# A change to a kernel

A Trainium2 kernel in Tile. Each change is traced through the code before it is run; then its result is given, and at the end why.

## The inputs

From the reference program:

~~~python
D_MODEL = 1024
BATCH = 1
SEQ = 512
DEPTH = 1
D_MIX = D_MODEL
D_RET = D_MIX // 2
D_POOL = D_MIX - D_RET
RET_HEADS = 8
RET_HEAD_DIM = D_RET // RET_HEADS
RET_CHUNK = 128
ROPE_BASE = 10000.0
POOL_WINDOWS = (2, 4, 8, 16)
POOL_GROUPS = len(POOL_WINDOWS)
POOL_GROUP_DIM = D_POOL // POOL_GROUPS
D_IN_PROJ = 4 * D_RET + D_POOL
N_EXPERTS = 32
TOP_K = 4
D_EXPERT = D_MODEL
SWIGLU_LIMIT = 7.0
SWIGLU_ALPHA = 1.702
PLE_DIM = 256
NORM_EPS = 1e-5
GN_EPS = 1e-5
CHUNK = 64
ROPE_THETA = 10000.0
RMS_EPS = 1e-6
NEG_INF = -1e30
A_HEADS = 8
A_HEAD_DIM = 64
A_WIDTH = A_HEADS * A_HEAD_DIM
IDX_HEADS = 8
IDX_DIM = 64
IDX_ROPE_DIM = 32
TOPK_MAX = 256
SPARSE_Q_BLOCK = 32
B_HEADS = 8
B_NOPE_DIM = 64
B_ROPE_DIM = 32
B_QK_DIM = B_NOPE_DIM + B_ROPE_DIM
B_V_DIM = 64
B_WIDTH = B_HEADS * B_V_DIM
Q_LORA = 384
KV_LORA = 256
DENSE_Q_BLOCK = 128
D_MIX_2 = A_WIDTH + B_WIDTH
_drawn_inputs = setup_inputs
def setup_inputs(seed=0):
    out = dict(first_inputs(seed))
    for name, value in second_inputs(seed + 1).items():
        if name != "x":
            out[name + "_2"] = value
    return out
def setup_inputs(seed=0):
    import zlib
    import numpy as np
    out = dict(_drawn_inputs(seed))
    spreads = {}
    factors = {'expert_b_gate_up': 5.548,
     'expert_b_down': 6.203,
     'norm_ple_w': 8.0,
     'norm_gain_2': 6.672,
     'a_q_norm_2': 8.0,
     'a_k_norm_2': 8.0,
     'b_q_latent_norm_2': 8.0,
     'b_kv_latent_norm_2': 8.0,
     'b_q_norm_2': 8.0,
     'b_k_norm_2': 8.0}
    for name, (base, spread) in spreads.items():
        noise = np.random.default_rng([zlib.crc32(name.encode()), seed]).standard_normal(out[name].shape)
        drawn = base * np.exp(spread * noise) if base else spread * noise
        out[name] = __import__('jax').numpy.asarray(drawn.astype(out[name].dtype))
    for name, factor in factors.items():
        out[name] = (out[name] * factor).astype(out[name].dtype)
    return out
~~~

## The kernel

This version passes the check below. Parts that the changes do not touch are left out, as marked.

~~~python
import math
from contextlib import ExitStack
import numpy as np
import concourse.bass as bass
import concourse.tile as tile
from concourse import mybir
F32 = mybir.dt.float32
F32R = mybir.dt.float32r
BF16 = mybir.dt.bfloat16
I32 = mybir.dt.int32
U32 = mybir.dt.uint32
AF = mybir.ActivationFunctionType
ALU = mybir.AluOpType
AX = mybir.AxisListType
S = 512
D = 1024
NE = 32
TOPK = 4
CAP = 96
FEW = 64
LESS = [i >= 2 and (i % 2 == 0 or i == 31) for i in range(NE)]
NT = 4
# ... lines 23 to 25 left out
BATCHES = {0: 2, 2: 2, 4: 4, 8: 8, 16: 8, 24: 8}
# ... lines 27 to 35 left out
def const_tables():
# ... lines 37 to 72 left out
    late = ("ident", "hneg", "mq", "mk")
    cols, parts, o = {}, ([], []), [0, 0]
# ... lines 75 to 85 left out
    for gi, w in enumerate((2, 4, 8, 16)):
# ... lines 87 to 95 left out
    tabs = []
    for d in (64, 32):
        half = d // 2
# ... lines 99 to 104 left out
class Kern:
# ... lines 106 to 109 left out
        self.ne = NE
# ... lines 111 to 113 left out
    def next(self, ring):
        ring.append(ring.pop(0))
        return ring[-1]
    def wchunk(self, src, k, n, dst=None, **kw):
        return self.split(self.load(src, k, n), k, n, dst, **kw)
    def load(self, src, k, n, parts=1):
        raw = self.next(self.wr).tile([128, k, n], F32, tag="wr", name="wr")
        for i in range(0, k, k // parts):
            self.nc.sync.dma_start(raw[:, i:i + k // parts], src[:, i:i + k // parts])
        return raw
    def split(self, raw, k, n, dst=None, parts=1, after=None):
        nc = self.nc
        if dst is None:
            pool = self.next(self.wh)
            dst = (pool.tile([128, k, n], F32R, tag="wh", name="wh"), pool.tile([128, k, n], F32R, tag="wl", name="wl"))
        hi, lo = dst
        if after is not None:
            nc.vector.tensor_copy(hi[:, 0, 0:1], after)
        for i in range(0, k, k // parts):
            sl = slice(i, i + k // parts)
            nc.scalar.activation(hi[:, sl], raw[:, sl], AF.Copy)
            nc.vector.tensor_tensor(out=lo[:, sl], in0=raw[:, sl], in1=hi[:, sl].bitcast(F32), op=ALU.subtract)
        return hi, lo
    def mm3(self, out, a, b, first, last):
        mm = self.nc.tensor.matmul
        mm(out, a[0], b[0], start=first, stop=False)
        mm(out, a[1], b[0], start=False, stop=False)
        mm(out, a[0], b[1], start=False, stop=last)
# ... lines 142 to 169 left out
    def transpose4(self, src, i0=0, n=4, m=128, pool=None):
        ps = (pool or self.tr).tile([128, n, m], F32, tag="tr", name="tr")
        for j in range(n):
            self.nc.tensor.transpose(ps[:, j, :], src[0:m, (i0 + j) * 128:(i0 + j + 1) * 128], self.c["ident"][0:m, 0:m])
        return ps
    def turn_in(self, src, dst, t, m=128, pool=None):
        sl = slice(t * 128, t * 128 + m)
        for j in range(2):
            self.split_in(self.transpose4(src, 4 * j, m=m, pool=pool), dst[j], sl)
    def split_in(self, ps, dst, sl):
        dh, dl = dst
        self.nc.scalar.activation(dh[:, :, sl], ps, AF.Copy)
        self.nc.vector.tensor_tensor(out=dl[:, :, sl], in0=ps, in1=dh[:, :, sl].bitcast(F32), op=ALU.subtract)
    def halves(self, pool, name):
        d = [(pool.tile([128, 4, S], F32R, tag=f"xh{j}", name=name + "h"), pool.tile([128, 4, S], F32R, tag=f"xl{j}", name=name + "l"))
# ... lines 185 to 188 left out
    def tok(self, t):
        return slice(t * 128, t * 128 + 128)
    def wsrc(self, w, k0, nk, n0, n):
        return w[k0 * 128:(k0 + nk) * 128, n0:n0 + n].rearrange("(k p) n -> p k n", p=128)
    def linear(self, w, n0, n, acts, epilogue, kt=8, by_tile=False, raw=None, then=None):
# ... lines 194 to 201 left out
        for pair in ((0, 1), (2, 3)):
            ps = {t: self.mm.tile([128, 512], F32, tag="mm", name="mm") for t in pair}
            for c0 in range(0, kt, ck):
                if c0 not in res:
                    res[c0] = self.split(raw[c0], ck, n, parts=2) if raw else self.wchunk(self.wsrc(w, c0, ck, n0, n), ck, n)
                hi, lo = res[c0]
                for t in pair:
                    for kk in range(ck):
                        k = c0 + kk
                        self.mm3(ps[t][:, 0:n], (ah[k][:, self.tok(t)], al[k][:, self.tok(t)]), (hi[:, kk, :], lo[:, kk, :]),
# ... lines 212 to 215 left out
            if then is not None:
                then()
                then = None
    def step(self):
        for f in list(self.fills):
            f[2] += f[1]
            while f[2] >= 1:
                f[2] -= 1
                if next(f[0], self) is self:
                    self.fills.remove(f)
                    break
    def fill(self, gen, rate):
        self.fills.append([gen, rate, 0.0])
        return self.fills[-1]
    def drain(self, gen=None):
        for f in list(self.fills):
            if gen is None or f[0] is gen:
                for _ in f[0]:
                    pass
                self.fills.remove(f)
    def resident(self, w, slots, **kw):
        return [[self.wchunk(self.wsrc(w, 4 * c, 4, n0, 512), 4, 512, slots[2 * i + c], **kw) for c in range(2)]
                for i, n0 in enumerate((0, 512))]
    def by_tile(self, res, acts, sl, order=(0, 1)):
        ah, al = acts
        out = []
        for half in res:
            ps = self.mm.tile([128, 512], F32, tag="mm", name="mm")
            for c in order:
                hi, lo = half[c]
                for kk in range(4):
                    k = 4 * c + kk
                    self.mm3(ps, (ah[k][:, sl], al[k][:, sl]), (hi[:, kk, :], lo[:, kk, :]),
                             c == order[0] and kk == 0, c == order[1] and kk == 3)
                self.step()
            out.append(ps)
# ... lines 252 to 254 left out
    def run(self):
        tc, nc, I = self.tc, self.nc, self.I
        with ExitStack() as g:
            self.con = g.enter_context(tc.tile_pool(name="con", bufs=1))
            self.dr = g.enter_context(tc.tile_pool(name="dr", bufs=1, space=bass.MemoryType.DRAM))
            self.h = self.con.tile([128, NT, D], F32, name="h")
            self.hn_d = self.dr.tile([S, D], F32, name="hn_d")
            self.y_d = self.dr.tile([S, D], F32, name="y_d")
            self.x2_d = self.dr.tile([S, D], F32, name="x2_d")
            wr = g.enter_context(tc.tile_pool(name="wr", bufs=2))
            wh = g.enter_context(tc.tile_pool(name="wh", bufs=2))
            with ExitStack() as a:
                wr2 = a.enter_context(tc.tile_pool(name="wr2", bufs=3))
                self.wr = [wr2, wr, wr2, wr, wr2]
                self.wh = [wh] * 2
                self.rp = a.enter_context(tc.tile_pool(name="rp", bufs=1))
                self.junk = self.rp.tile([128, D], BF16, name="junk")
                with ExitStack() as f:
# ... lines 273 to 279 stand in the diff
            with ExitStack() as f:
                self.back(f)
    def psum(self, f, name, mm, tr, **more):
        PS = bass.MemoryType.PSUM
        self.mm = f.enter_context(self.tc.tile_pool(name="mm" + name, bufs=mm, space=PS))
        self.tr = f.enter_context(self.tc.tile_pool(name="tr" + name, bufs=tr, space=PS))
    def angles(self, P):
        nc, I, c = self.nc, self.I, self.c
        pi32 = P.tile([128, NT], I32, name="pi32")
        nc.sync.dma_start(pi32, I["positions"].rearrange("b (t p) -> p (b t)", p=128))
# ... lines 290 to 299 left out
        nc.vector.tensor_tensor(out=kf, in0=kf, in1=kh, op=ALU.subtract)
        rem, parts = 2 * math.pi, []
        for _ in range(3):
            e = math.floor(math.log2(rem)) - 10
            q = math.floor(rem / 2.0 ** e) * 2.0 ** e
            parts.append(q)
            rem -= q
        parts.append(rem)
        for q in parts:
# ... lines 309 to 317 left out
    def rotate(self, o, x, cos, sin, T):
        nc = self.nc
        h, half = x.shape[1], x.shape[3]
# ... lines 321 to 323 left out
        nc.vector.tensor_tensor(out=o[:, :, 0, :], in0=o[:, :, 0, :], in1=t[:, :, 1, :], op=ALU.subtract)
        nc.vector.tensor_tensor(out=o[:, :, 1, :], in0=o[:, :, 1, :], in1=t[:, :, 0, :], op=ALU.add)
    def front(self, f):
        tc, nc, I = self.tc, self.nc, self.I
        self.psum(f, "f", 4, 4)
        P = f.enter_context(tc.tile_pool(name="fs", bufs=1))
        B8 = f.enter_context(tc.tile_pool(name="f8", bufs=4))
        A = f.enter_context(tc.tile_pool(name="fp", bufs=1))
        T2 = f.enter_context(tc.tile_pool(name="f2", bufs=2))
        T4 = f.enter_context(tc.tile_pool(name="f4", bufs=5))
# ... lines 334 to 336 left out
        ps = self.tr.tile([128, 512], F32, tag="tr", name="tr")
# ... lines 338 to 341 left out
        xs = [T4.tile([128, D], F32, tag="t4", name="xt") for _ in range(NT)]
        gain = T4.tile([128, D], F32, tag="t4", name="g_mix")
        first, last = slice(0, 512), slice(512, D)
# ... lines 345 to 358 left out
        for t in (2, 3):
            x_in(t, slice(0, D))
# ... lines 361 to 363 left out
        xd, acts = self.halves(A, "x")
        sq = P.tile([128, 2, NT], F32, name="sq")
        for half, ts in ((0, (0, 1)), (1, (0, 1)), (0, (2, 3)), (1, (2, 3))):
            o = (first, last)[half]
            for t in ts:
# ... lines 369 to 371 left out
                self.split_in(self.transpose4(x0, 4 * half), xd[half], self.tok(t))
        nc.vector.tensor_tensor(out=sq[:, 0], in0=sq[:, 0], in1=sq[:, 1], op=ALU.add)
        rn = self.rsqrt(sq[:, 0], NT, P, 1e-5, 1.0 / D)
# ... lines 375 to 381 left out
        qT = B8.tile([128, 4, S], F32, tag="b8", name="qT")
        kT = B8.tile([128, 4, S], F32, tag="b8", name="kT")
        u = self.h[:, :, 0:512]
        def rope(dst, is_k):
            def ep(t, ps):
# ... lines 387 to 391 left out
                tp = self.transpose4(flat)
                nc.scalar.activation(dst[:, :, self.tok(t)], tp, AF.Copy)
# ... lines 394 to 397 left out
        def keep(dst):
            def ep(t, ps):
                nc.scalar.activation(dst[:, t, :], ps, AF.Copy, scale=rn[:, t:t + 1])
# ... lines 401 to 405 left out
        ys = []
        def retain():
            st = {}
            for n in range(1, NT):
                ps = self.tr.tile([128, 4, 128], F32, tag="tr", name="tr")
# ... lines 411 to 420 left out
                yield
            for n in range(NT):
                tl = self.tok(n)
                sc = T4.tile([128, 2, 4, 128], F32, tag="t4", name="sc")
                pss = [self.tr.tile([128, 4, 128], F32, tag="tr", name="tr") for _ in range(2)]
                for hp in range(4):
                    for par in range(2):
                        rows = slice(64 * par, 64 * par + 64)
                        nc.tensor.matmul(pss[par][:, hp, :], kT[rows, hp, tl], qT[rows, hp, tl], start=True, stop=True)
                yield
                for par in range(2):
                    nc.vector.tensor_tensor(out=sc[:, par], in0=pss[par], in1=decay[:, par], op=ALU.mult)
                yps = self.tr.tile([128, 8, 64], F32, tag="tr", name="tr")
# ... lines 434 to 453 left out
                nc.vector.tensor_reduce(out=va, in_=sq, op=ALU.add, axis=AX.X)
# ... lines 455 to 457 left out
                ys.append(self.h[:, n, 512:1024])
                yield
        cd, cat = self.halves(A, "c")
        def pool_mix():
            band = B8.tile([128, 3, 4, 128], F32, tag="b8", name="band")
            nc.sync.dma_start(band, I["c_band"].rearrange("p (a b m) -> p a b m", a=3, b=4))
            pooled = B8.tile([128, 4, S], F32, tag="b8", name="pooled")
            for gi in range(4):
                ps = self.tr.tile([128, 4, 128], F32, tag="tr", name="tr")
                cl = self.tok(gi)
                for t in range(NT):
                    if t:
                        nc.tensor.matmul(ps[:, t, :], u[:, t - 1, cl], band[:, 2, gi, :], start=True, stop=False)
                    nc.tensor.matmul(ps[:, t, :], u[:, t, cl], band[:, 1 if t else 0, gi, :], start=(t == 0), stop=True)
                yield
                nc.scalar.activation(pooled[:, gi, :], ps.rearrange("p a b -> p (a b)"), AF.Copy)
# ... lines 474 to 478 left out
            for gi in range(4):
                ps = self.tr.tile([128, 512], F32, tag="tr", name="tr")
                nc.tensor.matmul(ps, wp[:, gi, :], pooled[:, gi, :], start=True, stop=True)
                yield
                nc.scalar.activation(ch[:, gi, :], ps, AF.Copy, scale=psc[:, gi:gi + 1])
                nc.vector.scalar_tensor_tensor(out=cl[:, gi, :], in0=ps, scalar=psc[:, gi:gi + 1], in1=ch[:, gi, :].bitcast(F32),
                                               op0=ALU.mult, op1=ALU.subtract)
        def silu(t, ps):
            gg = T2.tile([128, 512], F32, tag="v2", name="gg")
            nc.scalar.activation(gg, ps, AF.Silu, scale=rn[:, t:t + 1])
            nc.vector.tensor_tensor(out=ys[t], in0=ys[t], in1=gg, op=ALU.mult)
            self.split_in(self.transpose4(ys[t]), cd[1], self.tok(t))
# ... lines 491 to 493 left out
        nc.scalar.activation(T2.tile([128, 512], F32, tag="v2", name="early")[:, 0:1], ys[3][:, 0:1], AF.Silu)
# ... lines 495 to 497 left out
        own = [(B8.tile([128, 4, 512], F32R, tag="b8", name="woh"), B8.tile([128, 4, 512], F32R, tag="b8", name="wol")) for _ in range(2)]
# ... lines 499 to 502 left out
        R = f.enter_context(tc.tile_pool(name="fr", bufs=2))
        hT = [T4.tile([128, 8, 128], F32, tag="t4", name="hT") for _ in range(NT)]
        s2 = [[R.tile([128, 1], F32, tag=f"rs{t}{j}", name="rs", bufs=1) for j in range(2)] for t in range(NT)]
        def turned(t, half):
            o = slice(512 * half, 512 * half + 512)
            yield
            ps = self.transpose4(self.h[:, t, :], 4 * half)
            nc.scalar.activation(hT[t][:, 4 * half:4 * half + 4, :], ps, AF.Copy)
            self.sumsq(self.h[:, t, o], s2[t][half])
            yield
            if half:
                nc.scalar.dma_start(self.y_d[self.tok(t), :], self.h[:, t, :])
                yield from self.router(t, hT[t], s2[t], hg[t], R)
        hg = {}
        def gained(t, half):
            o = slice(512 * half, 512 * half + 512)
            hg[t] = hg.get(t, []) + [T2.tile([128, 512], F32, tag="rt1", name="hg")]
            nc.gpsimd.tensor_tensor(out=hg[t][half], in0=self.h[:, t, o], in1=self.rgain[:, o], op=ALU.mult)
        for t in range(NT):
            for half in range(2):
                o = slice(512 * half, 512 * half + 512)
# ... lines 524 to 528 left out
                self.fill(turned(t, half), 2.0)
        self.drain()
    def router_setup(self, T4):
        nc, I, c, C = self.nc, self.I, self.c, self.rp
        self.rgain = self.bcast_row(T4, I["norm_moe_w"], D, "g_moe", tag="t4")
# ... lines 534 to 548 left out
    def router(self, t, hT, s2, hg, T):
# ... lines 550 to 553 left out
        rs = self.rsqrt(ss, 1, T, 1e-5, 1.0 / D)
        for j in range(2):
            nc.scalar.activation(hg[j], hg[j], AF.Copy, scale=rs)
            nc.scalar.dma_start(self.hn_d[self.tok(t), 512 * j:512 * j + 512], hg[j])
        lp = self.tr.tile([128, 512], F32, tag="tr", name="tr")
        for k in range(8):
            nc.tensor.matmul(lp[:, 0:NE], hT[:, k, :], rw[:, k, :], start=(k == 0), stop=(k == 7))
        yield
# ... lines 562 to 572 left out
        gs = T.tile([128, 1], F32, tag="gs", name="gs")
        nc.scalar.activation(ge, tv[:, 0:4], AF.Exp, bias=nm, accum_out=gs)
        nc.vector.reciprocal(gs, gs)
        nc.vector.tensor_scalar(ge, ge, gs, None, op0=ALU.mult)
# ... lines 577 to 580 left out
        nc.vector.tensor_reduce(out=mk, in_=eq, op=ALU.add, axis=AX.X)
# ... lines 582 to 584 left out
        nc.vector.tensor_reduce(out=G[:, t, :], in_=eg, op=ALU.add, axis=AX.X)
        yield
        pp = self.tr.tile([128, 512], F32, tag="tr", name="tr")
        for a in range(t + 1):
            nc.tensor.matmul(pp[:, 0:NE], bf["before" if a == t else "ones"], mask[:, a, :], start=(a == 0), stop=(a == t))
# ... lines 590 to 592 left out
    def tokens(self, cols, n):
        tok = self.c["tok"].rearrange("p (a t) -> p a t", a=2)
        for t in range(NT):
            self.nc.gpsimd.tensor_copy(cols[:, t, :, 0:2], tok[:, :, t][:, None, :].to_broadcast([128, n, 2]))
    def gates(self, G, cols, n, T):
        nc = self.nc
        res = T.tile([128, NT, n], F32, tag=f"res{n}", name="res", bufs=1)
        nc.vector.tensor_copy(cols[:, :, :, 2], G)
        nc.vector.tensor_tensor(out=res, in0=G, in1=cols[:, :, :, 2], op=ALU.subtract)
        nc.vector.tensor_copy(cols[:, :, :, 3], res)
# ... lines 603 to 617 stand in the diff
                    nc.vector.tensor_scalar(oh.rearrange("p (k m) -> p k m", k=k), row, at, None, op0=ALU.is_equal)
# ... lines 619 to 624 stand in the diff
        z = T.tile([128, n], F32, tag="sz", name="sz")
        gi = T.tile([128, n], I32, tag=pre + "gi", name="gi")
        gt = T.tile([128, n], F32, tag=pre + "gt", name="gt")
        nc.vector.scalar_tensor_tensor(out=v, in0=tb[:, :, 0], scalar=16.0, in1=tb[:, :, 1], op0=ALU.mult, op1=ALU.add)
        nc.vector.tensor_scalar(z, v, 0.0, c["far"], op0=ALU.is_equal, op1=ALU.mult)
        nc.vector.scalar_tensor_tensor(out=v, in0=v, scalar=-1.0, in1=z, op0=ALU.add, op1=ALU.add)
# ... lines 631 to 637 stand in the diff
        for t in range(NT):
            nc.tensor.matmul(cp[:, 0:NE], self.bf["ones"], self.mask[:, t, :], start=(t == 0), stop=(t == NT - 1))
        key = P.tile([128, NE], F32, name="key")
        own = P.tile([128, NE], F32, name="own")
        rank = P.tile([128, 3], F32, name="rank")
        nc.vector.scalar_tensor_tensor(out=key, in0=cp[:, 0:NE], scalar=float(NE), in1=c["key"], op0=ALU.mult, op1=ALU.add)
        nc.vector.tensor_tensor(out=own, in0=key, in1=c["sel"], op=ALU.mult)
        nc.vector.tensor_reduce(out=rank[:, 0:1], in_=own, op=ALU.add, axis=AX.X)
        nc.vector.tensor_scalar(own, key, rank[:, 0:1], None, op0=ALU.is_gt)
        nc.vector.tensor_reduce(out=rank[:, 1:2], in_=own, op=ALU.add, axis=AX.X)
# ... lines 648 to 651 left out
        kp = self.tr.tile([128, 512], F32, tag="tr", name="tr")
# ... lines 653 to 660 left out
        nc.vector.tensor_tensor(out=cf[:, 0:NE], in0=cf[:, 0:NE], in1=c["caps"], op=ALU.subtract)
        nc.vector.tensor_scalar(cf[:, 0:NE], cf[:, 0:NE], 0.0, None, op0=ALU.max)
        nc.vector.tensor_reduce(out=cf[:, NE:NE + 1], in_=cf[:, 0:NE], op=ALU.max, axis=AX.X)
        self.beyond = P.tile([128, NE + 1], I32, name="beyond")
        nc.vector.tensor_copy(self.beyond, cf)
        tp = self.tr.tile([128, 512], F32, tag="tr", name="tr")
        for t in range(NT):
            nc.tensor.transpose(tp[0:64, self.tok(t)], self.by_e[:, t].rearrange("p a e -> p (a e)"), c["ident"])
        bt = T.tile([128, S], F32, tag="ag", name="by_t")[0:64]
        nc.scalar.activation(bt, tp[0:64, :], AF.Copy)
        bp = self.tr.tile([128, NT, 2, NE], F32, tag="tr", name="tr")
# ... lines 672 to 675 left out
    def moe(self, f, Q):
        tc, nc, I, c = self.tc, self.nc, self.I, self.c
        self.psum(f, "m", 3, 2)
        P = f.enter_context(tc.tile_pool(name="mp", bufs=1))
        T = f.enter_context(tc.tile_pool(name="mt", bufs=2))
# ... lines 681 to 684 left out
        bt = P.tile([128, 2 * D], F32R, name="bt")
        nc.gpsimd.memset(bt.bitcast(F32)[64:128, :], 0.0)
        ys = P.tile([128, 2, D], F32, name="ys")
        braw = ys.rearrange("p a n -> p (a n)")
        for r in (0, 32):
            nc.scalar.dma_start(braw[r:r + 32, :], I["expert_b_gate_up"][0])
        xgs = [P.tile([CAP, D], F32, name=f"xg{i}") for i in range(2)]
        for x in xgs:
            nc.gpsimd.memset(x, 0.0)
        tabs = {}
# ... lines 695 to 706 stand in the diff
                                         bounds_check=S - 1, oob_is_err=False)
        def pair(m, tag):
            t = T.tile([128, 8, 2 * m], F32R, tag=tag, name=tag)
# ... lines 710 to 719 stand in the diff
                for n in range(2):
                    bias(n, True)
            for c0 in range(0, 8, 2):
                w = raw.pop(0) if raw else self.load(src(c0 * 128, 256).rearrange("o (k p) n -> p (o k) n", p=128), 2, 1024)
                for kk in range(2):
                    k = c0 + kk
                    hi, lo = self.next(parts)
                    if raw:
                        nc.vector.tensor_copy(hi[:, 0:1], tabs[0][1])
                    nc.scalar.activation(hi, w[:, kk], AF.Copy)
                    nc.vector.tensor_tensor(out=lo, in0=w[:, kk], in1=hi.bitcast(F32), op=ALU.subtract)
                    if few:
                        for part in (hi, lo):
                            for n in range(2):
                                nc.tensor.matmul(ps[:, n, :], pair[2][:, k, :], part[:, n * 512:n * 512 + 512],
# ... lines 735 to 745 stand in the diff
                    raw = T.tile([128, 1024], F32, tag="gs", name="raw")[:, 0:512]
                    both = T.tile([128, 2, 512], F32R, tag="gs", name="both")
                    hi, lo = both[:, 0], both[:, 1]
                    nc.sync.dma_start(raw, src(k * 128, 128, n * 512, 512))
                    nc.scalar.activation(hi, raw, AF.Copy)
# ... lines 751 to 781 stand in the diff
            y = ys[0:m, self.n % 2, :]
            nc.scalar.activation(y, ps.rearrange("p a n -> p (a n)"), AF.Copy, scale=gate[0:m])
            for o in range(0, m, m // n):
                nc.gpsimd.indirect_dma_start(out=self.y_d[:, :], out_offset=bass.IndirectOffsetOnAxis(ap=rows[0:m // n], axis=0),
                                             in_=y[o:o + m // n], in_offset=None, bounds_check=S - 1, oob_is_err=False,
                                             compute_op=ALU.add)
        at = {}
        def expert(e):
            if e < 2:
                return bass.ds(e, 1)
            if e not in at:
                at[e] = nc.values_load(self.order[0:1, e:e + 1], engines=[mybir.EngineType.SP], min_val=0, max_val=NE - 1)
            return bass.ds(at[e], 1)
        def gate_up(e, half, raw=()):
            m = 128 if LESS[e] else CAP
            ps = self.mm.tile([m, 2, 512], F32, tag="mm", name="mm")
            def bias(n, first):
                r = FEW if LESS[e] else CAP
                nc.tensor.matmul(ps[0:r, n, :], sel[:, e:e + 1].to_broadcast([128, r]),
                                 bt[:, half * 1024 + n * 512:half * 1024 + n * 512 + 512], start=first, stop=False)
            ex = expert(e)
# ... lines 803 to 814 stand in the diff
            gt_d = self.dr.tile([rounds, CAP, NE], F32, name="gt_d")
            most = nc.values_load(self.beyond[0:1, NE:NE + 1], min_val=0, max_val=S)
            with tc.If(most > 0):
                for r in range(rounds):
                    for e0 in range(0, NE, 8):
                        gi, gt = self.slots(e0, 8, Q, r)
                        for d, a in ((gi_d, gi), (gt_d, gt)):
                            nc.sync.dma_start(d[r, :, e0:e0 + 8], a[0:CAP])
                with tc.For_i(0, NE, 1) as i:
                    here = nc.values_load(self.beyond[0:1, bass.ds(i, 1)], min_val=0, max_val=S)
                    es = bass.ds(nc.values_load(self.order[0:1, bass.ds(i, 1)], min_val=0, max_val=NE - 1), 1)
                    for r in range(rounds):
                        with tc.If(here > CAP * r):
                            gi = T.tile([CAP, 1], I32, tag="rgi", name="ogi")
                            gt = T.tile([CAP, 1], F32, tag="rgt", name="ogt")
                            for d, a in ((gi_d, gi), (gt_d, gt)):
                                nc.sync.dma_start(a, d[r, :, bass.ds(i, 1)])
                            x = T.tile([128, 1024], F32, tag="gs", name="ox")[0:CAP]
                            nc.gpsimd.memset(x, 0.0)
# ... lines 834 to 840 stand in the diff
                                cols = slice(half * 1024, half * 1024 + 1024)
                                pieces(lambda a, n, b, m: wgu[es, a:a + n, half * 1024 + b:half * 1024 + b + m].rearrange("o a n -> (o a) n"),
                                       ps, xp, True, True)
                                b = ys[0:CAP, 0, :]
# ... lines 845 to 878 stand in the diff
        nc.vector.tensor_tensor(out=bt[32:64, :], in0=braw[32:64, :], in1=bt[32:64, :].bitcast(F32), op=ALU.subtract)
        gather(1)
        self.arrange(P, T, sel)
# ... lines 882 to 904 stand in the diff
        self.psum(f, "b", 3, 1)
        self.st = f.enter_context(tc.tile_pool(name="stb", bufs=3, space=PS))
        self.po = f.enter_context(tc.tile_pool(name="po", bufs=1, space=PS))
        X = f.enter_context(tc.tile_pool(name="bx", bufs=1, reuse_waits="tile"))
        pt = X.tile([128, NT, 256], F32, tag="xh0", name="pt")
        nc.sync.dma_start(pt, I["p"][0, 0].rearrange("(t p) n -> p t n", p=128))
        wp = X.tile([128, 2, 1024], F32, tag="xl0", name="wp")
        nc.sync.dma_start(wp, self.wsrc(I["ple_proj_w"][0], 0, 2, 0, 1024))
        php = X.tile([128, 2, 2, S], F32R, tag="xl1", name="php")
        wph = X.tile([128, 2, 1024], F32R, tag="xh1", name="wph")
        xd, acts = self.halves(X, "x2")
        s2 = X.tile([128, NT], F32, name="s2")
        with ExitStack() as g:
            self.embed(g, xd, acts, pt, wp, wph, php, s2)
        self.attention(f, X, acts, s2)
    def embed(self, f, xd, acts, pt, wp, wph, php, s2):
        tc, nc, I, c, h = self.tc, self.nc, self.I, self.c, self.h
        B8 = f.enter_context(tc.tile_pool(name="e8", bufs=1, reuse_waits="tile"))
        T4 = f.enter_context(tc.tile_pool(name="e4", bufs=8, reuse_waits="tile"))
        T2 = f.enter_context(tc.tile_pool(name="e2", bufs=2, reuse_waits="tile"))
        self.junk = B8.tile([128, D], BF16, name="junk2")
        def inverse(x, eps, tag):
            ss = T2.tile([128, 1], F32, tag=tag, name=tag)
            self.sumsq(x, ss)
            return self.rsqrt(ss, 1, T2, eps, 1.0 / D)
        def projected(pp):
            ph, pl = php[:, 0], php[:, 1]
            flat = pt.rearrange("p t n -> p (t n)")
            for j in range(2):
                ps = self.transpose4(flat, 4 * j, pool=self.st)
                for a in range(2):
                    sl = slice(256 * j, 256 * j + 256)
                    q = ps.rearrange("p (t k) m -> p k t m", k=2)[:, a]
                    o = ph[:, a, sl].rearrange("p (t m) -> p t m", t=2)
                    nc.scalar.activation(o, q, AF.Copy)
                    nc.vector.tensor_tensor(out=pl[:, a, sl].rearrange("p (t m) -> p t m", t=2), in0=q, in1=o.bitcast(F32), op=ALU.subtract)
            lo = [T2.tile([128, D], F32R, tag="xn", name="wpl") for _ in range(2)]
            nc.scalar.activation(wph, wp, AF.Copy)
            for k in range(2):
                nc.vector.tensor_tensor(out=lo[k], in0=wp[:, k, :], in1=wph[:, k, :].bitcast(F32), op=ALU.subtract)
            for t in range(NT):
                sl = self.tok(t)
                for n in range(2):
                    nn = slice(512 * n, 512 * n + 512)
                    ps = self.mm.tile([128, 512], F32, tag="mm", name="mm")
                    for k in range(2):
                        self.mm3(ps, (ph[:, k, sl], pl[:, k, sl]), (wph[:, k, nn], lo[k][:, nn]), k == 0, k == 1)
                    self.evac(pp[:, t, nn], ps)
        def routed(t):
            y = T4.tile([128, D], F32, tag="t4", name="y")
            nc.sync.dma_start(y, self.y_d[self.tok(t), :])
            return y
        def gather(t, y):
# ... lines 958 to 960 left out
            self.turn_in(y, xd, t, pool=self.st)
            rs[t] = inverse(ht, 1e-5, "ss")
        def gated(t, halves=(0, 1)):
            ht = h[:, t, :]
            for half in halves:
                o = slice(512 * half, 512 * half + 512)
# ... lines 967 to 971 left out
        def normed(t):
            ht = h[:, t, :]
            xn = T2.tile([128, D], F32, tag="xn", name="xn")
            nc.vector.tensor_tensor(out=xn, in0=ht, in1=g2, op=ALU.mult)
            self.turn_in(xn, xd, t, pool=self.st)
# ... lines 977 to 982 left out
        pp = B8.tile([128, NT, D], F32, name="pp")
        first = routed(0)
        gp = self.bcast_row(B8, I["norm_ple_w"], D, "g_ple")
# ... lines 986 to 988 left out
        res = self.resident(I["ple_gate_w"][0], [None, None] + own, parts=2, after=php[:, 1, 1, S - 1:S].bitcast(F32))
        gather(1, routed(1))
        gf = self.bcast_row(B8, I["final_norm_w"], D, "g_fin")
        g2 = self.bcast_row(B8, I["norm_gain_2"], D, "g_2")
# ... lines 993 to 997 left out
        for half in range(2):
# ... lines 999 to 1002 left out
    def attention(self, f, X, acts, s2):
        tc, nc, I, c = self.tc, self.nc, self.I, self.c
        P = f.enter_context(tc.tile_pool(name="bp", bufs=1, reuse_waits="tile"))
        slots = [f.enter_context(tc.tile_pool(name=f"b8{i}", bufs=1, reuse_waits="tile")) for i in range(7)]
        T2 = f.enter_context(tc.tile_pool(name="b2", bufs=2, reuse_waits="tile"))
        def big(slot, shape, name, dt=F32):
            return slots[slot].tile(shape, dt, tag="b8", name=name)
# ... lines 1010 to 1024 left out
        def gained(g, tabs, half, name):
            out = []
            for i, tab in enumerate(tabs):
# ... lines 1028 to 1031 left out
                out.append(o)
# ... lines 1033 to 1036 left out
        def turn_rope(o, x, tabs, t):
            o, x = (a.rearrange("p h (s d) -> p h s d", s=2) for a in (o, x))
            self.rotate(o, x, *(a[:, t, None].to_broadcast(list(x.shape)) for a in tabs), T2)
        w = I["w_in_2"][0]
        qiT = big(0, [128, 4, S], "qiT")
        kiT = P.tile([128, S], F32, name="kiT")
        wi = P.tile([128, NT, 8], F32, name="wi")
        def held(t, ps, n):
            x = T2.tile([128, 512], F32, tag="ev", name="ev", bufs=3)
            nc.scalar.activation(x[:, 0:n], ps[:, 0:n], AF.Copy, scale=1.0 if t is None else s2[:, t:t + 1])
            return x
        def ep_qi(t, ps):
# ... lines 1049 to 1051 left out
            nc.scalar.activation(o[:, :, 32:64], p3[:, :, 32:64], AF.Copy)
            turn_rope(o[:, :, 0:32], p3[:, :, 0:32], r32, t)
            tp = self.transpose4(o.rearrange("p h d -> p (h d)"))
            nc.scalar.activation(qiT[:, :, self.tok(t)], tp, AF.Copy)
# ... lines 1056 to 1058 left out
        def latent(x, n, gain, dh, dl, t):
# ... lines 1060 to 1065 left out
            tp = self.transpose4(o, 0, n // 128)
            nc.scalar.activation(dh[:, :, self.tok(t)], tp, AF.Copy)
            nc.vector.tensor_tensor(out=dl[:, :, self.tok(t)], in0=tp, in1=dh[:, :, self.tok(t)].bitcast(F32), op=ALU.subtract)
        def ep_ki(t, ps):
# ... lines 1070 to 1075 left out
            tp = self.transpose4(o.rearrange("p a d -> p (a d)"), 0, 1)
# ... lines 1077 to 1094 left out
                    ps = self.st.tile([128, 512], F32, tag="tr", name="tr")
# ... lines 1096 to 1120 left out
        def stream(tiles):
# ... lines 1122 to 1131 left out
                    scores[g] = ps = self.st.tile([128, 512], F32, tag="tr", name="tr")
# ... lines 1133 to 1135 left out
            for g, ((i, hs, _, v, vcol, out), grp, first, last) in enumerate(groups):
# ... lines 1137 to 1151 left out
                tp = self.transpose4(e, 0, nb, pool=self.st)
# ... lines 1153 to 1202 left out
        def dense(hf, qbT, kbT):
            def score(dst, hd, i, nk):
                nc.tensor.matmul(dst, qbT[0:100, hd, self.tok(i)], kbT[0:100, hd, 0:nk], start=True, stop=True)
            lo = 512 + 256 * hf
            return stream([(i, range(4), score, vb, lambda hd: slice(256 * hf + 64 * hd, 256 * hf + 64 * hd + 64),
                            om[:, i, lo:lo + 256]) for i in range(NT)])
        def ep_a(dst, tabs):
            def ep(t, ps):
# ... lines 1211 to 1221 left out
                tp = self.transpose4(o.rearrange("p h d -> p (h d)"))
# ... lines 1223 to 1291 left out
        ps = self.tr.tile([128, 4, 128], F32, tag="tr", name="tr")
# ... lines 1293 to 1300 left out
def kernel(**inputs):
# ... lines 1302 to 1304 left out
    tables, cols = const_tables()
# ... lines 1306 to 1314 left out
~~~

## The check

Each version is built for the chip and then run in the instruction-level simulator with its race detector on. The run must end, and the outputs must be finite and agree with the reference within bounds. A version can fail by a data race, a semaphore race, a deadlock, NaN or inf, wrong values, a read of memory that it has not written, or a refusal by the build. The simulator fills memory that was never written with NaN and refuses most reads of bytes that still belong to an earlier tile. Tile gives a tile its slot at its first write; tiles of one tag take their slots in the order in which the code first writes them, while other ready work may be reordered; a deadlock over slots is found when the kernel is built.

## Change 1, to the kernel above

~~~diff
--- before.py
+++ after.py
@@ -273,7 +273,7 @@
                     self.front(f)
                 with ExitStack() as f:
                     Q = f.enter_context(tc.tile_pool(name="mq", bufs=2, reuse_waits="tile"))
-                    more = [f.enter_context(tc.tile_pool(name=f"wr4{i}", bufs=1, reuse_waits="tile")) for i in range(5)]
+                    more = [f.enter_context(tc.tile_pool(name=f"wr4{i}", bufs=1, reuse_waits="tile")) for i in range(2)]
                     self.wr = [wr, wr2, wr, wr2, wr2] + more
                     self.moe(f, Q)
                 self.wr, self.wh = [wr], [wh]
@@ -603,15 +603,18 @@
         nc.vector.tensor_tensor(out=res, in0=res, in1=cols[:, :, :, 3], op=ALU.subtract)
         nc.vector.tensor_copy(cols[:, :, :, 4], res)
     def slots(self, i0, n, T, late=None):
+        for t3 in self.slots_by(i0, n, T, self.tr.tile([128, 512], F32, tag="tr", name="tr"), late):
+            pass
+        return t3
+    def slots_by(self, i0, n, T, ps, late=None):
         nc, c = self.nc, self.c
         pre = "m" if late is None else "o"
         by, cols = (self.by_e, self.tcols0) if i0 == 0 and late is None else (self.by_i, self.tcols)
-        ps = self.tr.tile([128, 512], F32, tag="tr", name="tr")
         for j in range(n):
             i = i0 + j
             for t in range(NT):
                 at = by[:, t, 0, i:i + 1]
-                oh = T.tile([128, 128], BF16, tag="oh", name="oh", bufs=6)
+                oh = T.tile([128, 128], BF16, tag="oh", name="oh", bufs=10)
                 if late is None:
                     k = 2 if LESS[i] else 1
                     row = self.bf["iota"][:, None, 0:128 // k].to_broadcast([128, k, 128 // k])
@@ -619,6 +622,7 @@
                 else:
                     nc.vector.tensor_scalar(oh, c["iota"], float((FEW if LESS[i] else CAP) + CAP * late), at, op0=ALU.add, op1=ALU.is_equal)
                 nc.tensor.matmul(ps[:, j * 5:j * 5 + 5], oh, cols[:, t, i, :], start=(t == 0), stop=(t == NT - 1))
+            yield
         tb = T.tile([128, n, 5], F32, tag="tb", name="tb")
         nc.vector.tensor_copy(tb, ps[:, 0:n * 5].rearrange("p (e c) -> p e c", c=5))
         v = T.tile([128, n], F32, tag="sv", name="sv")
@@ -631,7 +635,7 @@
         nc.vector.tensor_copy(gi, v)
         nc.vector.tensor_tensor(out=gt, in0=tb[:, :, 2], in1=tb[:, :, 3], op=ALU.add)
         nc.vector.tensor_tensor(out=gt, in0=gt, in1=tb[:, :, 4], op=ALU.add)
-        return gi, gt
+        yield gi, gt
     def arrange(self, P, T, sel):
         nc, c = self.nc, self.c
         cp = self.tr.tile([128, 512], F32, tag="tr", name="tr")
@@ -695,12 +699,27 @@
         X = {}
         halves = [[self.wh[0].tile([128, 2, 1024], F32R, tag=tag, name=tag) for tag in ("wh", "wl")] for _ in range(2)]
         parts = [[a[:, i] for a in pair] for i in range(2) for pair in halves]
+        parts += [[P.tile([128, 1024], F32R, name=f"w{k}{i}") for k in "hl"] for i in range(2)]
+        self.at_tile, self.late = 0, []
+        def later(stages):
+            self.late += [(self.at_tile + d, fn) for d, fn in stages]
+        def now(stages):
+            for _, fn in stages:
+                fn()
+        def next_tile(n=1):
+            self.at_tile += n
+            while due := [a for a in self.late if a[0] <= self.at_tile]:
+                a = min(due, key=lambda a: a[0])
+                self.late.remove(a)
+                a[1]()
+        def tables(e, t3):
+            for j in range(BATCHES[e]):
+                tabs[e + j] = [a[:, j:j + 1] for a in t3]
+        def table(e):
+            ps = self.mm.tile([128, 2, 512], F32, tag="mm", name="mm")
+            gen = self.slots_by(e, BATCHES[e], Q, ps[:, 0, :])
+            later([(j, lambda: next(gen)) for j in range(BATCHES[e])] + [(BATCHES[e] + 2, lambda: tables(e, next(gen)))])
         def gather(e):
-            if e in BATCHES:
-                n = BATCHES[e]
-                t3 = self.slots(e, n, Q)
-                for j in range(n):
-                    tabs[e + j] = [a[:, j:j + 1] for a in t3]
             m = FEW if LESS[e] else CAP
             nc.gpsimd.indirect_dma_start(out=xgs[e % 2][0:m], out_offset=None, in_=self.hn_d[:, :],
                                          in_offset=bass.IndirectOffsetOnAxis(ap=tabs[e][0][0:m], axis=0),
@@ -710,10 +729,15 @@
             return t[:, :, 0:m], t[:, :, m:2 * m], t
         def turned(x, m):
             p = pair(m, "x2")
-            self.turn_in(x, [(p[0][:, 4 * j:4 * j + 4], p[1][:, 4 * j:4 * j + 4]) for j in range(2)], 0, m)
-            return p
+            tp = {}
+            def begin(j):
+                tp[j] = self.transpose4(x, 4 * j, m=m)
+            def end(j):
+                self.split_in(tp[j], [a[:, 4 * j:4 * j + 4] for a in p[0:2]], slice(0, m))
+            return p, [(1, lambda: begin(0)), (3, lambda: begin(1)), (4, lambda: end(0)), (6, lambda: end(1))]
         def turn(e):
-            X[e] = turned(xgs[e % 2], FEW if LESS[e] else CAP)
+            X[e], stages = turned(xgs[e % 2], FEW if LESS[e] else CAP)
+            return stages
         A = {}
         def chunks(src, ps, pair, raw=(), bias=None, few=False):
             if bias is not None and not few:
@@ -735,11 +759,12 @@
                                                  start=k == 0 and part is hi, stop=k == 7 and part is lo)
                                 if bias is not None and k == 0 and part is hi:
                                     bias(n, False)
-                        continue
-                    for n in range(2):
-                        nn = slice(n * 512, n * 512 + 512)
-                        self.mm3(ps[:, n, :], (pair[0][:, k, :], pair[1][:, k, :]), (hi[:, nn], lo[:, nn]),
-                                 bias is None and k == 0, k == 7)
+                    else:
+                        for n in range(2):
+                            nn = slice(n * 512, n * 512 + 512)
+                            self.mm3(ps[:, n, :], (pair[0][:, k, :], pair[1][:, k, :]), (hi[:, nn], lo[:, nn]),
+                                     bias is None and k == 0, k == 7)
+                    next_tile()
         def pieces(src, ps, pair, first, last):
             for k in range(8):
                 for n in range(2):
@@ -751,31 +776,34 @@
                     nc.vector.tensor_tensor(out=lo, in0=raw, in1=hi.bitcast(F32), op=ALU.subtract)
                     self.mm3(ps[:, n, :], (pair[0][:, k, :], pair[1][:, k, :]), (hi, lo), first and k == 0, last and k == 7)
         wgu, wdn = I["expert_w_gate_up"][0], I["expert_w_down"][0]
+        def glu(gt, up):
+            def clamp(g, u):
+                nc.vector.tensor_scalar(gt, g, 7.0, None, op0=ALU.min)
+                nc.vector.tensor_scalar(up, u, 7.0, -7.0, op0=ALU.min, op1=ALU.max)
+            return (clamp, lambda: nc.scalar.activation(gt, gt, AF.Gelu_apprx_sigmoid),
+                    lambda: nc.vector.scalar_tensor_tensor(out=up, in0=up, scalar=1.0, in1=gt, op0=ALU.add, op1=ALU.mult))
         def clamped(ps, half, p):
             gu = ps.rearrange("p a (m s) -> p (a m) s", s=2)
-            gt = T.tile([CAP, 512], F32, tag="ag", name="ag")
-            up = T.tile([CAP, 512], F32, tag="au", name="au")
-            nc.vector.tensor_scalar(gt, gu[:, :, 0], 7.0, None, op0=ALU.min)
-            nc.vector.tensor_scalar(up, gu[:, :, 1], 7.0, -7.0, op0=ALU.min, op1=ALU.max)
-            nc.scalar.activation(gt, gt, AF.Gelu_apprx_sigmoid)
-            nc.vector.scalar_tensor_tensor(out=up, in0=up, scalar=1.0, in1=gt, op0=ALU.add, op1=ALU.mult)
-            o = slice(4 * half, 4 * half + 4)
-            self.split_in(self.transpose4(up, m=CAP), [a[:, o] for a in p[0:2]], slice(0, CAP))
+            gt, up = (T.tile([CAP, 512], F32, tag=tag, name=tag) for tag in ("ag", "au"))
+            clamp, gelu, mul = glu(gt, up)
+            tp = []
+            return [(3, lambda: clamp(gu[:, :, 0], gu[:, :, 1])), (5, gelu), (6, mul),
+                    (7, lambda: tp.append(self.transpose4(up, m=CAP))),
+                    (10, lambda: self.split_in(tp[0], [a[:, 4 * half:4 * half + 4] for a in p[0:2]], slice(0, CAP)))]
         def folded(ps, half, p):
             gs = T.tile([128, 2, 512], F32, tag="gs", name="gs")
-            nc.scalar.activation(gs, ps, AF.Copy)
             v = gs.rearrange("p a (m s) -> p (a m) s", s=2)
-            tp = self.tr.tile([128, 8, FEW], F32, tag="tr", name="tr")
-            for s in range(2):
-                for b in range(4):
-                    nc.tensor.matmul(tp[:, 4 * s + b, :], v[:, b * 128:b * 128 + 128, s], c["fold"], start=True, stop=True)
-            gt = T.tile([128, 4, FEW], F32, tag="ag", name="ag")
-            up = T.tile([128, 4, FEW], F32, tag="au", name="au")
-            nc.vector.tensor_scalar(gt, tp[:, 0:4], 7.0, None, op0=ALU.min)
-            nc.vector.tensor_scalar(up, tp[:, 4:8], 7.0, -7.0, op0=ALU.min, op1=ALU.max)
-            nc.scalar.activation(gt, gt, AF.Gelu_apprx_sigmoid)
-            nc.vector.scalar_tensor_tensor(out=up, in0=up, scalar=1.0, in1=gt, op0=ALU.add, op1=ALU.mult)
-            self.split_in(up, [a[:, 4 * half:4 * half + 4] for a in p[0:2]], slice(0, FEW))
+            gt, up = (T.tile([128, 4, FEW], F32, tag=tag, name=tag) for tag in ("ag", "au"))
+            clamp, gelu, mul = glu(gt, up)
+            tp = []
+            def fold():
+                tp.append(self.tr.tile([128, 8, FEW], F32, tag="tr", name="tr"))
+                for s in range(2):
+                    for b in range(4):
+                        nc.tensor.matmul(tp[0][:, 4 * s + b, :], v[:, b * 128:b * 128 + 128, s], c["fold"], start=True, stop=True)
+            return [(3, lambda: nc.scalar.activation(gs, ps, AF.Copy)), (4, fold), (6, lambda: clamp(tp[0][:, 0:4], tp[0][:, 4:8])),
+                    (7, gelu), (8, mul),
+                    (9, lambda: self.split_in(up, [a[:, 4 * half:4 * half + 4] for a in p[0:2]], slice(0, FEW)))]
         def scatter(ps, gate, rows, n=1):
             self.n += 1
             m = ps.shape[0]
@@ -803,12 +831,12 @@
             chunks(lambda r, n: wgu[ex, r:r + n, half * 1024:half * 1024 + 1024], ps, X[e], raw, bias, LESS[e])
             if half == 0:
                 A[e] = pair(FEW if LESS[e] else CAP, "a2")
-            (folded if LESS[e] else clamped)(ps, half, A[e])
+            later((folded if LESS[e] else clamped)(ps, half, A[e]))
         def down(e):
             ps = self.mm.tile([128 if LESS[e] else CAP, 2, 512], F32, tag="mm", name="mm")
             ex = expert(e)
             chunks(lambda r, n: wdn[ex, r:r + n, :], ps, A[e], few=LESS[e])
-            scatter(ps, tabs[e][1], tabs[e][0], 2 if LESS[e] else 1)
+            later([(3, lambda: scatter(ps, tabs[e][1], tabs[e][0], 2 if LESS[e] else 1))])
         def overflow():
             rounds = -(-(S - FEW) // CAP)
             gi_d = self.dr.tile([rounds, CAP, NE], I32, name="gi_d")
@@ -834,7 +862,8 @@
                             nc.gpsimd.indirect_dma_start(out=x, out_offset=None, in_=self.hn_d[:, :],
                                                          in_offset=bass.IndirectOffsetOnAxis(ap=gi[:, 0:1], axis=0),
                                                          bounds_check=S - 1, oob_is_err=False)
-                            xp = turned(x, CAP)
+                            xp, stages = turned(x, CAP)
+                            now(stages)
                             ap = pair(CAP, "a2")
                             for half in range(2):
                                 ps = self.mm.tile([CAP, 2, 512], F32, tag="mm", name="mm")
@@ -845,34 +874,37 @@
                                 row = I["expert_b_gate_up"][0, es, cols]
                                 nc.sync.dma_start(b, row.to_broadcast([CAP, 1024]))
                                 nc.vector.tensor_tensor(out=b, in0=ps.rearrange("p a n -> p (a n)"), in1=b, op=ALU.add)
-                                clamped(b.rearrange("p (a n) -> p a n", a=2), half, ap)
+                                now(clamped(b.rearrange("p (a n) -> p a n", a=2), half, ap))
                             ps = self.mm.tile([CAP, 2, 512], F32, tag="mm", name="mm")
                             pieces(lambda a, n, b, m: wdn[es, a:a + n, b:b + m].rearrange("o a n -> (o a) n"), ps, ap, True, True)
                             scatter(ps, gt, gi)
         def gated_bias():
-            bd = ys[:, 0, :]
+            bd = T.tile([128, D], F32, tag="gs", name="bd")
             for r in range(0, 128, NE):
                 nc.sync.dma_start(bd[r:r + NE], I["expert_b_down"][0])
-            g4 = T.tile([128, NT, 4, NE], F32, tag="gs", name="g4")
+            g4 = T.tile([128, NT, 4, NE], F32, tag="ag", name="g4")
             nc.vector.tensor_copy(g4, self.G[:, :, None, :].to_broadcast([128, NT, 4, NE]))
-            gT = T.tile([128, S], F32R, tag="au", name="gT")
-            bs = T.tile([128, D], F32R, tag="gs", name="bs")
+            gT = P.tile([128, S], F32R, name="gT")
+            bs = P.tile([128, D], F32R, name="bs")
             tp = self.tr.tile([128, 512], F32, tag="tr", name="tr")
             for t in range(NT):
                 nc.tensor.transpose(tp[:, self.tok(t)], g4[:, t].rearrange("p a e -> p (a e)"), c["ident"])
-            nc.scalar.activation(gT, tp, AF.Copy)
-            for r in (32, 96):
-                q = slice(r, r + NE)
-                nc.vector.tensor_tensor(out=gT[q], in0=tp[q], in1=gT[q].bitcast(F32), op=ALU.subtract)
-            nc.scalar.activation(bs, bd, AF.Copy)
-            nc.vector.tensor_tensor(out=bs[64:128], in0=bd[64:128], in1=bs[64:128].bitcast(F32), op=ALU.subtract)
-            for t in range(NT):
+            def parts():
+                nc.scalar.activation(gT, tp, AF.Copy)
+                for r in (32, 96):
+                    q = slice(r, r + NE)
+                    nc.vector.tensor_tensor(out=gT[q], in0=tp[q], in1=gT[q].bitcast(F32), op=ALU.subtract)
+                nc.scalar.activation(bs, bd, AF.Copy)
+                nc.vector.tensor_tensor(out=bs[64:128], in0=bd[64:128], in1=bs[64:128].bitcast(F32), op=ALU.subtract)
+            def products(t):
                 ps = self.mm.tile([128, 2, 512], F32, tag="mm", name="mm")
                 for n in range(2):
                     nc.tensor.matmul(ps[:, n, :], gT[:, self.tok(t)], bs[:, n * 512:n * 512 + 512], start=True, stop=True)
-                nc.scalar.activation(self.h[:, t, :], ps.rearrange("p a n -> p (a n)"), AF.Copy)
+                later([(3, lambda: nc.scalar.activation(self.h[:, t, :], ps.rearrange("p a n -> p (a n)"), AF.Copy))])
+            later([(3, parts)] + [(4 + 8 * t, lambda t=t: products(t)) for t in range(NT)])
         ne = self.ne
         self.gates(self.G[:, :, 0:2], self.tcols0, 2, T)
+        tables(0, self.slots(0, BATCHES[0], Q))
         gather(0)
         nc.vector.tensor_copy(bt[0:64, 0:1], tabs[0][1][0:64])
         nc.scalar.activation(bt[0:64, :], braw[0:64, :], AF.Copy)
@@ -882,23 +914,29 @@
         def early(i, dst):
             nc.sync.dma_start(dst, self.wsrc(wgu[i // 8], 2 * (i % 4), 2, 1024 * (i // 4 % 2), 1024))
             return dst
-        raws = [early(i + i // 8, self.next(self.wr).tile([128, 2, 1024], F32, tag="wr", name="wr")) for i in range(10)]
-        raws += [early(11 + i, self.h[:, 2 * i:2 * i + 2, :]) for i in range(2)]
+        raws = [early(i, self.next(self.wr).tile([128, 2, 1024], F32, tag="wr", name="wr")) for i in range(7)]
+        raws += [early(7 + i, self.h[:, 2 * i:2 * i + 2, :]) for i in range(2)]
         overflow()
-        raws.insert(8, early(8, ys))
-        turn(0)
+        raws.append(early(9, ys))
+        now(turn(0))
         for e in range(ne):
+            if e == 0:
+                table(2)
             gate_up(e, 0, raws)
             if e + 2 < ne:
                 gather(e + 2)
-            if e:
+            if 0 < e < ne - 1:
                 down(e - 1)
             if e + 1 < ne:
-                turn(e + 1)
+                later(turn(e + 1))
+            if e + 3 in BATCHES:
+                table(e + 3)
             gate_up(e, 1, raws)
-            if e == min(12, ne - 1):
+            if e == min(10, ne - 1):
                 gated_bias()
-        down(ne - 1)
+        for e in (ne - 2, ne - 1):
+            down(e)
+        next_tile(8)
     def back(self, f):
         tc, nc, I, c = self.tc, self.nc, self.I, self.c
         PS = bass.MemoryType.PSUM
~~~

### Trace

1. The diff, in order.
   - `more` shrinks from 5 pools to 2, which is three 8 KiB slots fewer.
   - `slots` becomes a wrapper over the generator `slots_by`, with `ps` passed in. `oh` goes from 6 to 10 buffers.
   - `parts` gains two pairs of P tiles, and a deferred queue (`later`, `now`, `next_tile`, `tables`, `table`) is added.
   - `gather` no longer builds tables.
   - `turned`, `clamped`, `folded`, `down` and `gated_bias` return or queue stages.
   - `chunks` calls `next_tile()` after each k.
   - `gT` and `bs` move to P, `bd` to tag gs and `g4` to tag ag.
   - `raws` go from 13 to 10. The loop is reordered, and the last two `down` calls stand after it with `next_tile(8)`.

2. Is there space? Removed: 3 × 8192 = 24576 bytes per partition. Added: four [128,1024] F32R tiles, 16384; `gT` 2048; `bs` 4096; four `oh`, 1024; together 23552. `bd` [128,1024] F32 is 4096, the size of `gs`; `g4` is 4·4·32·4 = 2048, the size of `ag`. The net change is −1024 bytes, so space shrinks. In PSUM, `mm` holds 3 tiles of 2 banks and `tr` 2 of one bank, 8 in all; the table's tile has the same mm shape.

3. Does the generator yield in step with its callers? For n=2 it yields after j=0 and j=1, then yields `gi, gt`. `table` queues n calls of `next(gen)` plus one at n+2, and that one gets the pair. `slots` returns the last yielded item. The lambdas hold `gen` and `e` of their own `table` call. For products, `lambda t=t` binds t, and the inner copy uses the function's own t and ps. No late binding goes wrong.

4. Are the tables there when `gather` reads `tabs`? Each `chunks` is 8 ticks.
   - e=0: table(2) has stages 0, 1, 4; gate_up(0,0) ends at 8; gather(2) comes after 4.
   - e=1: gate_up 17..24, down(0) 25..32, table(4) at 32 ends at 38; gather(4) stands at 48.
   - e=5: table(8) ends at T+10, and gather(8) follows gate_up(6,0) at T+16. e=13 and e=21 repeat this.
   - Batch 0 is built before gather(0), and gather(1) uses it too. `by_i` comes from `arrange`, which stands before the loop.

   Every name exists before use.

5. Are X and its source finished in time? turn(e+1) has stages 1, 3, 4, 6 inside the 8 ticks of gate_up(e,1), so X[e+1] is complete before gate_up(e+1,0). It reads `xgs[(e+1)%2]`; gather(e+3), which overwrites that buffer, is emitted after gate_up(e+1,0). The x2 tag has two slots: X[e] is being read and X[e−1] is done.

6. Is A read before it is written? The clamped split comes 10 ticks after its gate_up. gate_up(0,1) ends at 16, so its split runs at 26. down(0) starts its k=0 at 24; k=0,1 precede the split, but they read columns from half 0, split at 18. k=4, the first to need half 1, is emitted at tick 28. Middle trip, e=12, folded: split at +9, after k=0 of down. Last: gate_up(31,0) ends at U, half 0 is split at U+9, gate_up(31,1) ends at U+8, half 1 is split at U+17. down(30) spans U+8..U+16; down(31) k=0 stands before U+17 and reads half 0, while k=4 stands at U+20. In the two-slot tag a2, A[31] is first written at U+9, when only A[30] is still to be read, because down(29) ran at e=30. The order holds at both ends.

7. Can PSUM slots cycle? For tr with a clamped expert and down between the halves, tp lives T−1..T+2, begin(0) T+1..T+4, and begin(1) starts at T+3: two at once. For e=0 the clamped tp is at T+7, after the turn. The gated_bias `tp` lives X..X+3, and fold(10,1) starts at X+4. In `overflow`, `now(turned)` holds exactly two. For mm at e=5, T+1: down(4) waits until T+3, with gate_up(5,1) and the table, three in all. At T+8 down(4) is gone and gate_up(6,0) takes that slot. products(0) at X+4 comes after gate_up(10,1) has been copied out at X+3. No fourth tile is needed.

8. Three batches and two slots of `mgi`: batch 4 writes `gi` at tick 38, while batch 0 is still to be read by the scatter of expert 1, emitted at 59. Does that close a cycle? down(1) and its scatter need A[1], mm slots and `ys`, none of which depends on batch 4. Between 38 and 59 only gather(4) depends on batch 4, and turn(4) is queued only at e=3. The table's mm tile is freed by the copy into `tb`, which needs no `gi` slot. So the write waits and the other ready work goes ahead. Batch 8, at e=6, finds batch 2 finished: scatter(3) runs in e=4.

9. Do the accumulation groups in the table's bank harm each other? The Trainium skill's PSUM page says `first_mm` clears written-bits over the whole bank, not data. Each j does its four matmuls before the next start, at its own 5 columns. The weight matmuls put between go to other banks, since live tiles never share one. So no open group loses bits.

10. Do the early weights match their use? `raws` are 0..6 in seven ring turns: wr twice, wr2 three times, and two of `more`, exactly 2+3+1+1 slots. Then 7 and 8 go to `h`, and 9 to `ys` after `overflow()`. They pop in order 0..9, through chunk c0=2 of gate_up(1,0); then `load` takes c0=4. The first `ys` write by scatter is queued at 35, after raw 9 is read. `h` is written by products only after e=10. The copy from `tabs[0][1]` reads batch 0, still held for expert 1.

11. Do the moved `gated_bias` tiles hold? `bd` is written by DMAs at X and read at X+3. folded(10,1) takes the other gs slot at X+3. `g4` is in one ag slot, and folded(10,1) writes its `gt` at X+6. `gT` and `bs` are single P tiles, written at X+3 and read until X+28 with no rewriter. The last product is copied out at X+31, around e=12, well before the end.

12. Is anything left in the queue? The latest item is the scatter of expert 31 at +3; `next_tile(8)` empties it. Expert 30's scatter runs inside down(31). Each down from 0 to 31 occurs once: 0..29 for e=1..30, then 30 and 31. `self.n` still alternates `ys`, and its rewrites are ordered by tracked reads.

13. Operand legality: clamps read at most one PSUM tensor each, gelu and mul read SBUF, and `split_in` on `up` reads SBUF as before. The new weight parts are F32R written by ScalarE and VectorE. No gpsimd operand is in PSUM.

14. Weighing: no step found a fault. The riskiest new access is down(e) reading A[e] while half 1 is split late; it is closed by the +10 and +9 stages falling before k=4 of `down`. Next in risk is the wait of batch 4 on a scatter emitted later, closed by that scatter and what it needs not depending on the batch. The forecast is that the version should pass.

Verdict before the run: it passes the check (chance of passing: 86 in 100).

### Result

The version passed the check. It also gave the right result on a Trainium2 chip.

## Why change 1 passed

A near version read memory that it had not written, or went out of bounds:

~~~text
RuntimeError: Attempt to read data for sbuf tensor a2_15236 (id: 2285) accessed memory that's potentially conflicting with
  - a2_14724 (line 728, 
~~~

From that version to this one:

~~~diff
--- before.py
+++ after.py
@@ -926,5 +926,5 @@
             if e + 2 < ne:
                 gather(e + 2)
-            if e:
+            if 0 < e < ne - 1:
                 down(e - 1)
             if e + 1 < ne:
@@ -935,5 +935,6 @@
             if e == min(10, ne - 1):
                 gated_bias()
-        down(ne - 1)
+        for e in (ne - 2, ne - 1):
+            down(e)
         next_tile(8)
     def back(self, f):
~~~

The easiest place to break is the second half of the last expert's activations. The rule comes from the code and the message: each read in `down(e)` must be emitted after the queued `split_in` that fills the half of `A[e]` it reads. `LESS[31]` is true, so `folded` queues that split at +9.

Let `gate_up(31, 1)` end at tick T. In this version `down(30)` takes the eight ticks to T+8. `down(31)` then emits k=0 at T+8, the split follows at T+9, and k=4, the first read of half 1, stands at T+12. Half 0 was split at T+1. The lines that keep this are `if 0 < e < ne - 1:` and `for e in (ne - 2, ne - 1):`.

The near version ran `down(30)` between the halves, then `down(ne - 1)` straight after T. Its k=4 to k=7 stood at T+4 to T+7, all before T+9. Half 1 of that `a2` tile was unwritten, in a slot an earlier tile had held. The message names two `a2` tiles, which fits; that they are `A[31]` and, with two slots, `A[29]` is likely, since the message is cut.

For experts 0 to 29, `gate_up(e + 1, 0)` supplies the eight ticks before `down(e)`; expert 30 has sixteen, from both halves of expert 31.

The trace in hindsight. The forecast was right. Step 6 decided it: it ran the last trip, with half 1 split at U+17 and k=4 of `down(31)` at U+20. Recounted, these are T+9 and T+12, and agree. Step 8 rested on how the builder lets "other ready work" go ahead of the batch 4 write. The pass settles that this slot wait makes no cycle at build. It also shows that the PSUM slots of step 7 close no cycle and that the space of step 2 suffices; the sum there recounts to −1024 bytes. The pass on the chip is a run of this version only; no chip run of the near version is shown.

To carry over. When stages are deferred by a tick count, recount for the last iteration how many ticks stand between queueing a write and the first read of it, because the work that supplied those ticks in the loop is missing there.
